# A change to a kernel

A Trainium2 kernel in Tile for eight cores. Each change is traced through the code before it is run; then its result is given, and at the end why.

## The inputs

From the reference program:

~~~python
D_MODEL = 1024
BATCH = 1
SEQ = 256
DEPTH = 2
DN_HEADS = 4
DN_DK = 128
DN_DV = 128
DN_CONV = 4
DN_CHUNK = 64
DN_WIDTH = DN_HEADS * DN_DV
POOL_WINDOWS = (2, 4, 8, 16)
POOL_GROUP = 128
POOL_WIDTH = POOL_GROUP * len(POOL_WINDOWS)
SA_HEADS = 4
SA_HEAD_DIM = 128
SA_WIDTH = SA_HEADS * SA_HEAD_DIM
IDX_HEADS = 4
IDX_DIM = 64
TOPK_MAX = 256
Q_BLOCK = 128
ROPE_THETA = 10000.0
NORM_EPS = 1e-6
N_BRANCH = 3
BRANCH_WIDTH = 512
SPLIT_SIZES = (DN_WIDTH, DN_WIDTH, DN_WIDTH, DN_WIDTH, DN_HEADS, DN_HEADS,
               POOL_WIDTH, POOL_WIDTH,
               SA_WIDTH, SA_WIDTH, SA_WIDTH, SA_WIDTH, IDX_HEADS * IDX_DIM, IDX_DIM, IDX_HEADS,
               N_BRANCH * D_MODEL)
IN_WIDTH = sum(SPLIT_SIZES)
kernel_name = 'hybrid_deltanet_pool_dsa'
_drawn_inputs = setup_float32
def setup_float32(seed: int = 0) -> dict:
    key = jax.random.key(0)
    ks = jax.random.split(key, 16)
    f32 = jnp.float32
    x = jax.random.normal(ks[0], (BATCH, SEQ, D_MODEL), f32)
    norm_g = 1.0 + 0.02 * jax.random.normal(ks[1], (DEPTH, D_MODEL), f32)
    w_in = jax.random.normal(ks[2], (DEPTH, D_MODEL, IN_WIDTH), f32) * D_MODEL ** -0.5
    gate_b = 0.02 * jax.random.normal(ks[3], (DEPTH, N_BRANCH, D_MODEL), f32)
    conv_w = jax.random.normal(ks[4], (DEPTH, DN_CONV, 3 * DN_WIDTH), f32) * DN_CONV ** -0.5
    a_log = jnp.log(jax.random.uniform(ks[5], (DEPTH, DN_HEADS), f32, minval=1.0, maxval=16.0))
    dt = jnp.exp(jax.random.uniform(ks[6], (DEPTH, DN_HEADS), f32, minval=float(np.log(1e-3)), maxval=float(np.log(1e-1))))
    dt_bias = dt + jnp.log(-jnp.expm1(-dt))
    dn_onorm = 1.0 + 0.02 * jax.random.normal(ks[7], (DEPTH, DN_DV), f32)
    pool_w = jax.random.normal(ks[8], (DEPTH, len(POOL_WINDOWS), POOL_GROUP, POOL_GROUP), f32) * POOL_GROUP ** -0.5
    pool_scale = 1.0 + 0.1 * jax.random.normal(ks[9], (DEPTH, POOL_WIDTH), f32)
    q_norm = 1.0 + 0.02 * jax.random.normal(ks[10], (DEPTH, SA_HEAD_DIM), f32)
    k_norm = 1.0 + 0.02 * jax.random.normal(ks[11], (DEPTH, SA_HEAD_DIM), f32)
    w_branch = jax.random.normal(ks[12], (DEPTH, N_BRANCH, BRANCH_WIDTH, D_MODEL), f32) * BRANCH_WIDTH ** -0.5
    w_out = jax.random.normal(ks[13], (DEPTH, D_MODEL, D_MODEL), f32) * D_MODEL ** -0.5
    return {'x': x, 'norm_g': norm_g, 'w_in': w_in, 'gate_b': gate_b, 'conv_w': conv_w,
            'a_log': a_log, 'dt_bias': dt_bias, 'dn_onorm': dn_onorm, 'pool_w': pool_w,
            'pool_scale': pool_scale, 'q_norm': q_norm, 'k_norm': k_norm,
            'w_branch': w_branch, 'w_out': w_out}
def setup_float32(seed=0):
    import zlib
    import numpy as np
    out = dict(_drawn_inputs(seed))
    spreads = {}
    factors = {'gate_b': 8.0, 'dn_onorm': 6.107, 'q_norm': 8.0, 'k_norm': 8.0}
    for name, (base, spread) in spreads.items():
        noise = np.random.default_rng([zlib.crc32(name.encode()), seed]).standard_normal(out[name].shape)
        drawn = base * np.exp(spread * noise) if base else spread * noise
        out[name] = jnp.asarray(drawn.astype(out[name].dtype))
    for name, factor in factors.items():
        out[name] = (out[name] * factor).astype(out[name].dtype)
    return out
def setup_inputs():
    return {k: jnp.asarray(v).astype(jnp.bfloat16) for k, v in setup_float32(0).items()}
~~~

## The kernel

This version passes the check below. Parts that the changes do not touch are left out, as marked.

~~~python
import contextlib
import numpy as np
import ml_dtypes
from concourse import mybir
import concourse.bass as bass
ACT = mybir.ActivationFunctionType
ALU = mybir.AluOpType
AX = mybir.AxisListType
F32 = mybir.dt.float32
BF = mybir.dt.bfloat16
GROUPS = [list(range(8))]
T = 256
EPS = 1e-6
NEG = -1e30
KOFF = 1e30
NF = 1152
ORDERED = {mybir.EngineType.PE, mybir.EngineType.Activation, mybir.EngineType.DVE, mybir.EngineType.Pool}
STAGES = ((1, 2), (2, 8), (8, 32), (32, 128))
def input_shard_spec():
    return {}
def make_consts():
    bf = ml_dtypes.bfloat16
# ... lines 23 to 31 left out
    def rope(d):
        inv = 10000.0 ** (-np.arange(0, d, 2, dtype=np.float32) / d)
        a = np.arange(T, dtype=np.float32)[:, None] * inv.astype(np.float32)[None]
        f = lambda x: np.ascontiguousarray(x.reshape(2, 128, d // 2).transpose(1, 0, 2)).astype(np.float32)
        return np.stack([f(np.cos(a)), f(np.sin(a))], 2)
# ... lines 37 to 47 left out
def kernel(tc, ins, outs):
    nc = tc.nc
    out = outs[0]
    V, S, G, PE, SY = nc.vector, nc.scalar, nc.gpsimd, nc.tensor, nc.sync
    w_in, w_br, w_out = ins["w_in"], ins["w_branch"], ins["w_out"]
    cn = {k: nc.inline_tensor(np.ascontiguousarray(v), name="c_" + k) for k, v in make_consts().items()}
    with tc.sbuf_pool(name="keep", bufs=1) as kp, tc.sbuf_pool(name="work", bufs=2) as wp, \
            tc.psum_pool(name="ps", bufs=1) as pp:
        def bank(i, shape, dt=F32, name="p"):
            return pp.tile(shape, dt, name=name, tag=f"b{i}", bufs=1)
        cB = kp.tile([128, 5, 128], BF, name="cB")
        identb, neg = cB[:, 0, :], cB[:, 1:5, :]
        xt = kp.tile([128, 2, 1024], BF, name="xt")
# ... lines 61 to 65 left out
        grow = kp.tile([16, 128], BF, name="grow")
        S.dma_start(out=grow[:], in_=ins["norm_g"].rearrange("l (k p) -> (l k) p", p=128))
        warm = kp.tile([1, 1], F32, name="warm")
        G.memset(warm[:], 0.0)
        S.activation(warm[:], warm[:], ACT.Tanh)
        rows = kp.tile([50, 128], BF, name="rows")
        V.memset(rows[0:18, :], 0.0)
        def load_rows():
            SY.dma_start(out=rows[18:24, :], in_=ins["gate_b"][:, :, bass.ds(pid * 128, 128)].rearrange("l n p -> (l n) p"))
            SY.dma_start(out=rows[24:26, :], in_=ins["pool_scale"][:, bass.ds(h * 128, 128)])
# ... lines 76 to 78 left out
        cF = kp.tile([128, NF], F32, name="cF")
# ... lines 80 to 83 left out
        alb = kp.tile([128, 2, 2, 4], BF, name="alb")
        onehot = kp.tile([128, 4], F32, name="onehot")
        G.dma_start(out=alb[:, 0], in_=ins["a_log"][:, :].partition_broadcast(128))
        G.dma_start(out=alb[:, 1], in_=ins["dt_bias"][:, :].partition_broadcast(128))
        G.dma_start(out=onehot[:], in_=cn["onehot"][bass.ds(h, 1), :, :].rearrange("o p s -> p (o s)"))
        onesf = kp.tile([128, 128], F32, name="onesf")
        V.memset(onesf[:], 1.0)
        onesb = kp.tile([128, 1], BF, name="onesb")
        V.memset(onesb[:], 1.0)
        mhalf = kp.tile([128, 4], F32, name="mhalf")
        V.memset(mhalf[:], -0.5)
        phalf = kp.tile([128, 4], F32, name="phalf")
        V.memset(phalf[:], 0.5)
        payB = kp.tile([128, T], BF, name="payB")
        G.memset(payB[:], 0.0)
        W = []
        for l in range(2):
            d = {}
            d["main"] = [kp.tile([128, 8, 128], BF, name=f"wm{l}_{i}") for i in range(4)]
            d["ext"] = kp.tile([128, 8, 324], BF, name=f"we{l}")
            d["u"] = kp.tile([128, 8, 128], BF, name=f"wu{l}", tag="wu")
            d["zp"] = kp.tile([128, 8, 128], BF, name=f"wz{l}", tag="wz")
            d["gate"] = [kp.tile([128, 8, 128], BF, name=f"wg{l}_{i}") for i in range(3)]
            d["br"] = kp.tile([128, 12, 128], BF, name=f"wb{l}")
            d["out"] = kp.tile([128, 8, 128], BF, name=f"wo{l}")
            d["poolw"] = kp.tile([128, 128], BF, name=f"wp{l}")
            W.append(d)
        poolm = kp.tile([128, 2, T], BF, name="poolm")
        qkn = kp.tile([128, 2, 2, 128], BF, name="qkn")
        onr = kp.tile([128, 2, 128], BF, name="onr")
        r = pid // 4
        def wload(dst, l, col, n, eng=SY):
            eng.dma_start(out=dst, in_=w_in[l, :, bass.ds(col, n)].rearrange("(k p) c -> p k c", p=128))
# ... lines 117 to 130 left out
        def load_pool(l):
            d = W[l]
            if l == 0:
                SY.dma_start(out=poolm[:], in_=cn["poolm"][bass.ds(h, 1), :, :, :].rearrange("o p s t -> p (o s) t"))
            wload(d["u"][:], l, 2056 + h * 128, 128)
            wload(d["zp"][:], l, 2568 + h * 128, 128)
            SY.dma_start(out=d["poolw"][:], in_=ins["pool_w"][l, bass.ds(h, 1), :, :].rearrange("o p c -> p (o c)"))
        def load_gates(l):
            for n in range(3):
                wload(W[l]["gate"][n][:], l, 5452 + n * 1024 + pid * 128, 128)
        def load_tail(l):
            d = W[l]
            SY.dma_start(out=d["br"][:], in_=w_br[l, :, :, bass.ds(pid * 128, 128)].rearrange("n (k p) c -> p (n k) c", p=128))
            SY.dma_start(out=d["out"][:], in_=w_out[l, :, bass.ds(pid * 128, 128)].rearrange("(k p) c -> p k c", p=128))
# ... lines 145 to 148 left out
        x_own = kp.tile([128, 2, 128], BF, name="x_own")
        SY.dma_start(out=x_own[:], in_=ins["x"][0, :, bass.ds(pid * 128, 128)].rearrange("(t p) c -> p t c", p=128))
        load_main(1)
        cmb = kp.tile([128, 128], BF, name="cmb")
        gk = kp.tile([128, 16], F32, name="gk")
        colv = kp.tile([128, 50], F32, name="colv")
        gb = kp.tile([128, 6], F32, name="gb")
        psh = kp.tile([128, 2], F32, name="psh")
        on5 = kp.tile([128, 2, 128], F32, name="on5")
        jk0 = kp.tile([128, 1024], BF, name="jk0")
        jk1 = kp.tile([128, 1024], BF, name="jk1")
        wz = kp.tile([128, 512], BF, name="wzero")
        V.memset(wz[:], 0.0)
        idb2 = kp.tile([128, 128], BF, name="idb2")
        G.tensor_scalar(idb2[:], identb, 2.0, None, ALU.mult)
        pat = "R p f -> S p R f"
        buf = lambda nm, shp, dt: kp.tile(shp, dt, name=nm)
        xhi = [kp.tile([128, 8, T], BF, name="xhi0")]
        xlo = [kp.tile([128, 8, T], BF, name="xlo0")]
        xss = buf("xss", [128, 8, 2], F32)
        ssx = [buf(f"ssx{l}", [128, 2], F32) for l in range(2)]
        def keep_warm(n, bk, src=None):
            pw = bank(bk, [128, 512], F32, "pw")
            src = wz[:] if src is None else src
            for _ in range(n):
                PE.matmul(pw[:, 0:src.shape[-1]], src[:, 0:128], src, start=True, stop=True)
# ... lines 175 to 200 left out
        def last_lo(xf):
            for k in (6, 7):
                G.tensor_tensor(xlo[0][:, k, :], xf[:, k - 6, :], xhi[0][:, k, :], ALU.subtract)
        def columns_mm(bk):
            pcol = bank(bk, [128, 50], BF, "pcol")
            PE.transpose(pcol[:], rows[:], cB[0:50, 0, 0:50])
            return pcol
        def columns_ev(pcol):
            V.tensor_copy(colv[:], pcol[:])
            V.tensor_scalar(gb[:], colv[:, 18:24], 0.5, None, ALU.mult)
            V.tensor_scalar(psh[:], colv[:, 24:26], 0.5, None, ALU.mult)
        for l in range(2):
            d = W[l]
            L = f"_{l}"
            k1 = lambda nm, shp, dt: kp.tile(shp, dt, name=nm + L, tag=nm)
            xh, xl = xhi[0], xlo[0]
            rstd = k1("rstd", [128, 2], F32)
            rstdb = k1("rstdb", [128, T], F32)
            payA = k1("payA", [128, T], BF)
            yA = kp.tile([128, 8, T], BF, name=f"yA{l}", tag="yA")
            yB = kp.tile([128, 8, T], BF, name=f"yB{l}", tag="yB")
            tg = k1("tg", [128, 3, T], F32)
            def mk_rstd():
                if l == 1:
                    V.tensor_reduce(ssx[1][:], xss[:].rearrange("p k t -> p t k"), AX.X, ALU.add)
                ms = k1("ms", [128, 2], F32)
                V.tensor_scalar(ms[:], ssx[l][:], 1.0 / 1024, EPS, ALU.mult, ALU.add)
                G.tensor_tensor(rstd[:], ms[:], mhalf[:, 0:2], ALU.pow)
                if l == 1:
                    G.tensor_copy(yB[:, 0, 0:2], rstd[:])
            def bcast_rows(ps, col):
                for t in range(2):
                    PE.matmul(ps[:, t * 128:(t + 1) * 128], col[:, t:t + 1].to_broadcast([128, 128]), identf,
                              start=True, stop=True)
            def chan(ps, wblk):
                for k in range(8):
                    PE.matmul(ps, wblk[:, k, :], xh[:, k, :], start=(k == 0), stop=(k == 7))
            def tok(ps, wsl, t, lo=False):
                n = 16 if lo else 8
                for i in range(n):
                    s_ = xh if i < 8 else xl
                    PE.matmul(ps, s_[:, i % 8, t * 128:(t + 1) * 128], wsl(i % 8), start=(i == 0), stop=(i == n - 1))
            def silu2(dst, src, shape, nm):
                th = wp.tile(shape, F32, name="th" + nm)
                S.activation(th[:], src, ACT.Tanh, scale=0.5)
                V.scalar_tensor_tensor(dst, th[:], 1.0, src, ALU.add, ALU.mult)
            def mk_cdiag(ll, cd=None, which=(1, 0, 2), eng=G):
                cd = cd or kp.tile([128, 3, 4, 128], BF, name=f"cdiag{ll}")
                for i in which:
                    for j in range(4):
                        c0 = 26 + i * 8 + ll * 4 + j
                        eng.tensor_scalar(cd[:, i, j, :], identb, colv[:, c0:c0 + 1], None, ALU.mult)
                return cd
            def dn_head():
                if l == 0:
                    first_x(False, None, mk_rstd)
                cdiag = kp.tile([128, 3, 4, 128], BF, name="cdiag0") if l == 0 else cds[0]
# ... lines 258 to 273 left out
                if l == 1:
                    chan(pvv[:], d["main"][2])
                bcast_rows(prb[:], rstd)
                if l == 0:
                    chan(pvv[:], d["main"][2])
                S.copy(rstdb[:], prb[:])
                oh = onehot[:].unsqueeze(1)
                aed = k1("aed", [128, 2, 4], F32)
                V.tensor_tensor(aed[:], alb[:, :, l, :], oh.to_broadcast([128, 2, 4]), ALU.mult)
                aeh = k1("aeh", [128, 2], F32)
                V.tensor_reduce(aeh[:], aed[:], AX.X, ALU.add)
# ... lines 285 to 291 left out
                nea2 = k1("nea2", [128, 2], F32)
                V.tensor_scalar(nea2[:], nea[:].to_broadcast([128, 2]), -1.0, None, ALU.mult)
                sba = k1("sba", [128, 4, 4], F32)
                V.tensor_tensor(sba[:], pba[:].rearrange("p t (j h) -> p (t j) h", h=4), oh.to_broadcast([128, 4, 4]), ALU.mult)
                ba = k1("ba", [128, 2, 2], F32)
                V.tensor_reduce(ba[:].rearrange("p t j -> p (t j)"), sba[:], AX.X, ALU.add)
                V.tensor_tensor(ba[:], ba[:], rstd[:].unsqueeze(2).to_broadcast([128, 2, 2]), ALU.mult)
                yv = k1("yv", [128, 2], F32)
                V.tensor_scalar(yv[:], ba[:, :, 1], aeh[:, 1:2], None, ALU.add)
# ... lines 301 to 313 left out
                def conv_mm(i, bk):
                    pc = bank(bk, [128, T], F32, "pc")
                    for j in range(4):
                        PE.matmul(pc[:], cdiag[:, i, j, :], xc[i][:, 1 + j:1 + j + T], start=(j == 0), stop=(j == 3))
                    return pc
                def conv_act(i, pc):
                    silu2(act[i][:], pc[:], [128, T], f"c{i}")
# ... lines 321 to 358 left out
                def mk_lm(n, eng):
                    eng.tensor_tensor(Lm[n][:], Lg[:], neg[:, n:n + 1, :].to_broadcast([128, 2, 128]), ALU.mult)
                def ev(t, which, ps, nm):
                    o = wp.tile([128, 128], BF, name=f"{nm}{t}")
                    if (t + which) % 2 == 0:
                        S.copy(o[:], ps[:])
                    else:
                        V.tensor_copy(o[:], ps[:])
                    return o
                E, ET = [None, None], [None, None]
# ... lines 369 to 377 left out
                th2 = wp.tile([128, T], F32, name="thc2")
                S.activation(th2[:], pc2[:], ACT.Tanh, scale=0.5)
                for t in range(2):
                    e0 = wp.tile([128, 128], BF, name=f"E{t}")
# ... lines 382 to 389 left out
            def dn():
                with tc.manual_schedule(engines=ORDERED):
                    dn_tail(*dn_head())
            def dn_tail(act, nk, av, ik, DT0, DT1, Lm, ev, E, ET, conv_mm):
                kT, qT = act[1], act[0]
                N, NT, P, Q = [None] * 2, [None] * 2, [None] * 2, [None] * 2
                tb = lambda t, i: bank(2 + 2 * t + i, [128, 128], F32, "pch")
                def step_a(n):
                    for t in range(2):
                        pa, pb = tb(t, 0), tb(t, 1)
                        PE.matmul(pb[:], Lm[n][:, t, :], ET[t][:], start=True, stop=True)
                        PE.matmul(pa[:], ET[t][:], Lm[n][:, t, :], start=True, stop=True)
                        NT[t], N[t] = ev(t, 0, pb, "NT"), ev(t, 1, pa, "N")
                def step_b():
                    for t in range(2):
                        pa, pb = tb(t, 0), tb(t, 1)
                        PE.matmul(pa[:], identb, E[t][:], start=True, stop=False)
                        PE.matmul(pa[:], NT[t][:], E[t][:], start=False, stop=True)
                        PE.matmul(pb[:], identb, identb, start=True, stop=False)
                        PE.matmul(pb[:], N[t][:], NT[t][:], start=False, stop=True)
                        P[t], Q[t] = ev(t, 0, pa, "P"), ev(t, 1, pb, "Q")
                def step_c(last):
                    for t in range(2):
                        pa = tb(t, 0)
                        PE.matmul(pa[:], Q[t][:], P[t][:], start=True, stop=True)
                        if not last:
                            pb = tb(t, 1)
                            PE.matmul(pb[:], P[t][:], Q[t][:], start=True, stop=True)
                        E[t] = ev(t, 0, pa, "E")
                        if not last:
                            ET[t] = ev(t, 1, pb, "ET")
                def silu_tail(dst, th_, src):
                    V.scalar_tensor_tensor(dst, th_, 1.0, src, ALU.add, ALU.mult)
                def tokp(ps, w, t, k0, k1_):
                    for k in range(k0, k1_):
                        PE.matmul(ps, xh[:, k, t * 128:(t + 1) * 128], w[:, k, :], start=(k == 0), stop=(k == 7))
                def chanp(ps, w, k0, k1_):
                    for k in range(k0, k1_):
                        PE.matmul(ps, w[:, k, :], xh[:, k, :], start=(k == 0), stop=(k == 7))
                pgs = [None] * 3
                def gate_part(n, k0, k1_):
                    if k0 == 0:
                        pgs[n] = bank((7, 6, 0)[n], [128, T], F32, "pg")
                    chanp(pgs[n][:], d["gate"][n], k0, k1_)
                def gate_ev(n):
                    V.tensor_tensor(tg[:, n, :], pgs[n][:], rstdb[:], ALU.mult)
# ... lines 436 to 440 left out
                th0 = wp.tile([128, T], F32, name="thc0")
# ... lines 442 to 476 left out
                for t in range(2):
                    S.activation(ut[:, t, :], pu[:, t, :], ACT.Copy, scale=rstd[:, t:t + 1])
                tokp(pzz[:, 0, :], d["main"][3], 0, 4, 8)
                step_a(3)
# ... lines 481 to 484 left out
                chanp(pzp[:], d["zp"], 0, 2)
                step_c(True)
                zz = k1("zz", [128, 2, 128], F32)
                for t in range(2):
                    S.activation(zz[:, t, :], pzz[:, t, :], ACT.Copy, scale=rstd[:, t:t + 1])
                chanp(pzp[:], d["zp"], 2, 4)
                pz = bank(2, [128, 128], F32, "pz")
                PE.matmul(pz[:], E[0][:], b[:, 0, :], start=True, stop=True)
                chanp(pzp[:], d["zp"], 4, 8)
                z = [k1(f"z{t}", [128, 128], BF) for t in range(2)]
                yo = k1("yo", [128, 2, 128], BF)
                so = [k1(f"so{t}", [128, 1], F32) for t in range(2)]
                ro = [k1(f"ro{t}", [128, 1], F32) for t in range(2)]
                zzo = k1("zzo", [128, 2, 128], F32)
                zs = k1("zs", [128, 2, 128], F32)
                zps = k1("zps", [128, T], F32)
                zp = k1("zp", [128, T], F32)
                thz = k1("thdz", [128, 2, 128], F32)
                S.activation(thz[:], zz[:], ACT.Tanh, scale=0.5)
                V.tensor_copy(z[0][:], pz[:])
                V.tensor_tensor(zp[:], pzp[:], rstdb[:], ALU.mult)
                G.tensor_tensor(zzo[:], zz[:], on5[:, l:l + 1, :].to_broadcast([128, 2, 128]), ALU.mult)
                pr = bank(3, [128, 128], F32, "pr")
                PE.matmul(pr[:], A21[:], z[0][:], start=True, stop=True)
                po1 = bank(4, [128, 128], F32, "po1")
                PE.matmul(po1[:], A0[:, 128:256], z[0][:], start=True, stop=False)
                po0 = bank(5, [128, 128], F32, "po0")
                PE.matmul(po0[:], A0[:, 0:128], z[0][:], start=True, stop=True)
                r2 = k1("r2", [128, 128], BF)
                V.scalar_tensor_tensor(r2[:], pr[:], -1.0, b[:, 1, :], ALU.mult, ALU.add)
                ppl = bank(1, [128, T], F32, "ppl")
                for t in range(2):
                    PE.matmul(ppl[:], ut[:, t, :], poolm[:, t, :], start=(t == 0), stop=(t == 1))
                gate_part(0, 0, 4)
                thp = k1("thp", [128, T], F32)
                junk = wp.tile([128, 128], F32, name="junk")
                S.activation(junk[:], po0[:], ACT.Square, accum_out=so[0][:])
                pld = k1("pld", [128, T], BF)
                S.copy(pld[:], ppl[:])
                S.activation(thp[:], zp[:], ACT.Tanh, scale=0.5)
                pz2 = bank(2, [128, 128], F32, "pz2")
                PE.matmul(pz2[:], E[1][:], r2[:], start=True, stop=True)
                V.tensor_copy(z[1][:], pz2[:])
                V.scalar_tensor_tensor(zs[:], thz[:], 1.0, zzo[:], ALU.add, ALU.mult)
                def norm(t):
                    V.scalar_tensor_tensor(so[t][:], so[t][:], 1.0 / 128, nq[:, t:t + 1], ALU.mult, ALU.add)
                    G.tensor_tensor(ro[t][:], so[t][:], mhalf[:, 0:1], ALU.pow)
                def emit(t, po, bk):
                    V.scalar_tensor_tensor(yo[:, t, :], po[:], ro[t][:], zs[:, t, :], ALU.mult, ALU.mult)
                    pt = bank(bk, [128, 128], BF, "pty")
                    PE.transpose(pt[:], yo[:, t, :], identb)
                    return pt
                norm(0)
                gate_part(0, 4, 6)
                pmx = bank(1, [128, T], F32, "pmx")
                PE.matmul(pmx[:], d["poolw"][:], pld[:], start=True, stop=True)
                PE.matmul(po1[:], A1[:], z[1][:], start=False, stop=True)
                silu_tail(zps[:], thp[:], zp[:])
                gate_part(0, 6, 8)
                gate_part(1, 0, 8)
                S.activation(junk[:], po1[:], ACT.Square, accum_out=so[1][:])
                norm(1)
                V.scalar_tensor_tensor(payB[:], pmx[:], psh[:, l:l + 1], zps[:], ALU.mult, ALU.mult)
                pt0 = emit(0, po0, 2)
                S.copy(payA[:, 0:128], pt0[:])
                gate_ev(0)
                gate_part(2, 0, 4)
                pt1 = emit(1, po1, 3)
                gate_ev(1)
                gate_part(2, 4, 8)
                V.tensor_copy(payA[:, 128:256], pt1[:])
                gate_ev(2)
            def mk_rope(ll):
                r = []
                for i in range(2):
                    c_ = kp.tile([128, 2, 4, 64], F32, name=f"rg{ll}_{i}")
                    for t in range(2):
                        G.tensor_tensor(c_[:, t], qkn[:, ll].rearrange("p i (a b) -> p (i a) b", a=2),
                                        ropea[:, t, i:i + 1, :].to_broadcast([128, 4, 64]), ALU.mult)
                    r.append(c_)
                return r
            def sa():
                with tc.manual_schedule(engines=ORDERED):
                    sa_body()
            def sa_body():
                if l == 0:
                    first_x(True, tg, mk_rstd)
                    last_lo(tg)
                sc = 128.0 ** -0.5
                rot = [k1(f"rot{t}", [128, 6, 64], F32) for t in range(2)]
                sidx = [k1(f"sidx{t}", [128, 324], F32) for t in range(2)]
                iT = [k1(f"iT{t}", [128, 3, 128], F32) for t in range(2)]
                qkT = k1("qkT", [128, 2, T], F32)
                vt = k1("vt", [128, 2, 128], BF)
                cm = [cm1[:, 128:256], cm1]
                cur = [k1(f"cur{t}", [128, 128 * (t + 1)], F32) for t in range(2)]
                pi = [bank(t, [128, 324], F32, "pi") for t in range(2)]
                for k in range(8):
                    for t in range(2):
                        PE.matmul(pi[t][:], xh[:, k, t * 128:(t + 1) * 128], d["ext"][:, k, 0:324], start=(k == 0), stop=False)
                for t in range(2):
                    for k in range(8):
                        PE.matmul(pi[t][:], xl[:, k, t * 128:(t + 1) * 128], d["ext"][:, k, 0:324], start=False, stop=(k == 7))
                for t in range(2):
                    S.activation(sidx[t][:], pi[t][:], ACT.Copy, scale=rstd[:, t:t + 1])
                prb = bank(5, [128, T], F32, "prb")
                bcast_rows(prb[:], rstd)
                pcol = columns_mm(6) if l == 0 else None
                pq = [bank((2, 7)[t], [128, 2, 128], F32, "pqk") for t in range(2)]
                proj = lambda t, i: tok(pq[t][:, i, :], lambda k: d["main"][i][:, k, :], t, lo=True)
                for t in range(2):
                    xv = sidx[t][:, 0:320].rearrange("p (a i) -> p a i", i=32)
                    m1 = wp.tile([128, 10, 32], F32, name="m1")
                    m2 = wp.tile([128, 10, 32], F32, name="m2")
                    cb = lambda i: ropei[:, t, i:i + 1, :].to_broadcast([128, 10, 32])
                    V.tensor_tensor(m1[:], xv, cb(0), ALU.mult)
                    (G if t else V).tensor_tensor(m2[:], xv, cb(1), ALU.mult)
                    v1 = m1[:].rearrange("p (a b) i -> p a b i", b=2)
                    v2 = m2[:].rearrange("p (a b) i -> p a b i", b=2)
                    V.tensor_tensor(rot[t][:, 0:5, 0:32], v1[:, :, 0, :], v2[:, :, 1, :], ALU.subtract)
                    V.tensor_tensor(rot[t][:, 0:5, 32:64], v1[:, :, 1, :], v2[:, :, 0, :], ALU.add)
                    pt = bank(3 + t, [128, 3, 128], F32, "pti")
                    for i in range(2):
                        PE.transpose(pt[:, i, :], rot[t][:, 2 * i:2 * i + 2, :].rearrange("p a b -> p (a b)"), identf)
                    if t == 0:
                        S.copy(rstdb[:], prb[:])
                    S.copy(rot[t][:, 5, :], rot[t][:, 4, :])
                    PE.transpose(pt[:, 2, :], rot[t][:, 4:6, :].rearrange("p a b -> p (a b)"), identf)
                    S.copy(iT[t][:], pt[:])
                    if t == 0:
                        proj(0, 1)
                if l == 0:
                    columns_ev(pcol)
                    G.tensor_copy(cmb[:], cm1[:, 128:256])
                rg = mk_rope(l)
                rl = [k1(f"rl{t}", [128, 4, 128 * (t + 1)], F32) for t in range(2)]
                pds = []
                for t in range(2):
                    n = 128 * (t + 1)
                    pds.append([bank((5, 6, 0, 1)[t * 2 + e], [128, 2, n], F32, "pd") for e in range(2)])
                    for e in range(2):
                        lo = e * 64
                        for g_ in range(2):
                            for s_ in range(t + 1):
                                PE.matmul(pds[t][e][:, g_, s_ * 128:(s_ + 1) * 128], iT[t][lo:lo + 64, g_, :], iT[s_][lo:lo + 64, 2, :],
                                          start=True, stop=True)
                for e in range(2):
                    S.activation(rl[0][:].rearrange("p (g e) n -> p e g n", e=2)[:, e], pds[0][e][:], ACT.Relu)
                for e in range(2):
                    for g_ in range(2):
                        S.activation(rl[1][:, 2 * g_ + e, :], pds[1][e][:, g_, :], ACT.Relu)
                m8 = [k1(f"m8{t}", [128, 8], F32) for t in range(2)]
                sqs = k1("sqs", [128, 4], F32)
                rq = k1("rq", [128, 4], F32)
                def qk_pow(t):
                    c2 = slice(2 * t, 2 * t + 2)
                    G.tensor_scalar(sqs[:, c2], sqs[:, c2], 128.0 * EPS, None, ALU.add)
                    G.tensor_tensor(sqs[:, c2], sqs[:, c2], mhalf[:, 0:2], ALU.pow)
                def qk_scale(t):
                    c2 = slice(2 * t, 2 * t + 2)
                    V.scalar_tensor_tensor(rq[:, c2], sqs[:, c2], 128.0 ** 0.5, rstd[:, t:t + 1].to_broadcast([128, 2]), ALU.mult, ALU.mult)
                top = lambda t: V.max(m8[t][:], cur[t][:])
                drop = lambda t: V.match_replace(cur[t][:], m8[t][:], cur[t][:], -KOFF)
                jk = wp.tile([128, 128], F32, name="junk")
                def square(t, i):
                    S.activation(jk[:], pq[t][:, i, :], ACT.Square, scale=rstd[:, t:t + 1], accum_out=sqs[:, 2 * t + i:2 * t + i + 1])
                proj(0, 0)
                for i in (1, 0):
                    square(0, i)
                for t, hs in ((0, (0, 2, 1, 3)), (1, (0, 2, 1, 3))):
                    prev = cm[t]
                    for j, hh in enumerate(hs):
                        V.scalar_tensor_tensor(cur[t][:], rl[t][:, hh, :], sidx[t][:, 320 + hh:321 + hh], prev, ALU.mult, ALU.add)
                        prev = cur[t][:]
                        if t == 1 and j < 2:
                            (top, drop)[j](0)
                        if t == 1 and j == 2:
                            qk_pow(0)
                qk_scale(0)
                proj(1, 1)
                proj(1, 0)
                xns = [wp.tile([128, 2, 128], F32, name="xn") for _ in range(2)]
                rts = [wp.tile([128, 2, 128], F32, name="rt") for _ in range(2)]
                def unit(t):
                    for i in range(2):
                        S.activation(xns[t][:, i, :], pq[t][:, i, :], ACT.Copy, scale=rq[:, 2 * t + i:2 * t + i + 1])
                nm = [[wp.tile([128, 4, 64], F32, name=f"n{i}") for i in range(2)] for t in range(2)]
                def rope_a(t):
                    xv = xns[t][:].rearrange("p i (a b) -> p (i a) b", a=2)
                    for i in range(2):
                        G.tensor_tensor(nm[t][i][:], xv, rg[i][:, t], ALU.mult)
                def rope_b(t):
                    v1, v2 = [nm[t][i][:].rearrange("p (i a) b -> p i a b", a=2) for i in range(2)]
                    G.tensor_tensor(rts[t][:, :, 0:64], v1[:, :, 0, :], v2[:, :, 1, :], ALU.subtract)
                    G.tensor_tensor(rts[t][:, :, 64:128], v1[:, :, 1, :], v2[:, :, 0, :], ALU.add)
                unit(0)
                rope_a(0)
                for i in (1, 0):
                    square(1, i)
                qk_pow(1)
                rope_b(0)
                for rd in range(2):
                    top(1)
                    top(0)
                    if rd == 1:
                        qk_scale(1)
                    drop(1)
                    drop(0)
                unit(1)
                rope_a(1)
                rope_b(1)
                pv = bank(3, [128, 2, 128], F32, "pv")
                for tt in range(2):
                    tok(pv[:, tt, :], lambda k: d["main"][2][:, k, :], tt)
                pzc = bank(4, [128, T], F32, "pzc")
                chan(pzc[:], d["main"][3])
                for tt in range(2):
                    S.activation(vt[:, tt, :], pv[:, tt, :], ACT.Copy, scale=rstd[:, tt:tt + 1])
                zr = k1("zr", [128, T], F32)
                S.copy(zr[:], pzc[:])
                def to_chan(t, bk):
                    pt = bank(bk, [128, 2, 128], F32, "ptq")
                    for i in range(2):
                        PE.transpose(pt[:, i, :], rts[t][:, i, :], identf)
                    S.copy(qkT[:, :, t * 128:(t + 1) * 128], pt[:])
                def gate_mm(n, bk):
                    pg = bank(bk, [128, T], F32, "pg")
                    chan(pg[:], d["gate"][n])
                    return pg
                grs, gzs = [None] * 3, [None] * 3
                def gate_copy(n, pg):
                    grs[n] = k1(f"gr{n}", [128, T], F32)
                    S.copy(grs[n][:], pg[:])
                def gate_mul(n):
                    G.tensor_tensor(tg[:, n, :], grs[n][:], rstdb[:], ALU.mult)
                lgc = [k1(f"lgc{t}", [128, 128 * (t + 1)], F32) for t in range(2)]
                def logits(t, bk):
                    n = 128 * (t + 1)
                    pl = bank(bk, [128, n], F32, "pl")
                    PE.matmul(pl[:], qkT[:, 0, t * 128:(t + 1) * 128], qkT[:, 1, 0:n], start=True, stop=False, skip_group_check=True)
                    PE.matmul(pl[:, n - 128:n], identb, cmb[:], start=False, stop=True, skip_group_check=True)
                    return pl
                zc = k1("zc", [128, T], F32)
                th = k1("thz", [128, T], F32)
                zcs = k1("zcs", [128, T], F32)
                zc = k1("zc", [128, T], F32)
                th = k1("thz", [128, T], F32)
                zcs = k1("zcs", [128, T], F32)
                for n, bk in ((0, 5), (1, 6), (2, 0)):
                    gate_copy(n, gate_mm(n, bk))
                to_chan(0, 1)
                to_chan(1, 3)
                pls = [logits(t, (2, 7)[t]) for t in range(2)]
                for t in range(2):
                    S.activation(lgc[t][:], pls[t][:], ACT.Copy, scale=sc)
                G.tensor_tensor(zc[:], zr[:], rstdb[:], ALU.mult)
                S.activation(th[:], zc[:], ACT.Tanh, scale=0.5)
                gate_mul(0)
                gate_mul(1)
                G.tensor_tensor(zcs[:], th[:], zc[:], ALU.mult)
                G.tensor_tensor(zcs[:], zcs[:], zc[:], ALU.add)
                gate_mul(2)
                nl = [k1(f"nl{t}", [128, 128 * (t + 1)], F32) for t in range(2)]
                pe_ = [k1(f"pe{t}", [128, 128 * (t + 1)], BF) for t in range(2)]
                mn = k1("mn", [128, 2], F32)
                rs = k1("rs", [128, 2], F32)
                pT_ = [k1(f"pT{t}", [128, t + 1, 128], BF) for t in range(2)]
                scores = lambda t: V.scalar_tensor_tensor(nl[t][:], cur[t][:], KOFF, lgc[t][:], ALU.add, ALU.subtract)
                low = lambda t: V.tensor_reduce(mn[:, t:t + 1], nl[t][:], AX.X, ALU.min)
                expo = lambda t: S.activation(pe_[t][:], nl[t][:], ACT.Exp, bias=mn[:, t:t + 1], scale=-1.0, accum_out=rs[:, t:t + 1])
                for rd in range(2, 8):
                    top(1)
                    (top if rd < 7 else scores)(0)
                    drop(1)
                    (drop if rd < 7 else low)(0)
                scores(1)
                low(1)
                expo(0)
                expo(1)
                for t in (0, 1):
                    V.reciprocal(rs[:, t:t + 1], rs[:, t:t + 1])
                    V.tensor_scalar(pe_[t][:], pe_[t][:], rs[:, t:t + 1], None, ALU.mult)
                for t in (0, 1):
                    pts = [bank((3, 4, 1)[t + k], [128, 128], BF, "tpp") for k in range(t + 1)]
                    for k in range(t + 1):
                        PE.transpose(pts[k][:], pe_[t][:, k * 128:(k + 1) * 128], identb)
                    for k in range(t + 1):
                        if k == 0:
                            S.copy(pT_[t][:, k, :], pts[k][:])
                        else:
                            V.tensor_copy(pT_[t][:, k, :], pts[k][:])
                for t in (0, 1):
                    pav = bank(5 + t, [128, 128], F32, "pav")
                    for k in range(t + 1):
                        PE.matmul(pav[:], vt[:, k, :], pT_[t][:, k, :], start=(k == 0), stop=(k == t))
                    V.scalar_tensor_tensor(payA[:, t * 128:(t + 1) * 128], pav[:], 0.5, zcs[:, t * 128:(t + 1) * 128], ALU.mult, ALU.mult)
            if l == 0:
                cds = []
            else:
                mk_rstd()
            with tc.If(pid < 4, preferred_fallthrough_block=(l == 0), label=f"arm{l}") as cmp:
                dn()
            with cmp.Else():
                sa()
            post = tc.manual_schedule(engines={mybir.EngineType.PE, mybir.EngineType.Activation, mybir.EngineType.DVE})
            post.__enter__()
            if l == 0:
                gch = kp.tile([128, 1], F32, name="gch")
                V.tensor_scalar(gch[:], gk[:, bass.ds(pid + 8, 1)], 0.5, None, ALU.mult)
            with tc.collective(replica_groups=GROUPS, shared_outs=[yB[:], yA[:]], sems=2) as cc:
                ib = cc.remote_dma_broadcast_einops(yB[:], payB[:], remote_sem=cc.sems[0], repeat=pat)
                ia = cc.remote_dma_broadcast_einops(yA[:], payA[:], remote_sem=cc.sems[1], repeat=pat)
                for n in (1, 0, 2):
                    S.activation(tg[:, n, :], tg[:, n, :], ACT.Tanh, bias=gb[:, l * 3 + n:l * 3 + n + 1], scale=0.5)
                if l == 0:
                    keep_warm(7, 7)
                    PE.addr_align(256, offset=20, max_nops=0)
                cc.wait_inc(cc.sems[0], ib, acquire=[yB[:]])
                cc.wait_inc(cc.sems[1], ia, acquire=[yA[:]])
            pay_m = k1("pay_m", [128, T], BF)
            tmp = [None] * 3
            for n in (1, 0, 2):
                pm = bank(n, [128, T], F32, "pm")
                for k in range(4):
                    rhs = (yA[:, k, :], yB[:, k, :], yA[:, 4 + k, :])[n]
                    PE.matmul(pm[:], d["br"][:, n * 4 + k, :], rhs, start=(k == 0), stop=(k == 3))
                tmp[n] = wp.tile([128, T], F32, name=f"tm{n}")
                V.scalar_tensor_tensor(tmp[n][:], tg[:, n, :], 1.0, pm[:], ALU.add, ALU.mult)
                if n == 1 and l == 1:
                    keep_warm(3, 7)
                if n == 0:
                    macc = k1("macc", [128, T], F32)
                    V.tensor_tensor(macc[:], tmp[0][:], tmp[1][:], ALU.add)
            V.tensor_tensor(pay_m[:], macc[:], tmp[2][:], ALU.add)
            mT = kp.tile([128, 8, T], BF, name=f"mT{l}", tag="mT")
            with tc.collective(replica_groups=GROUPS, shared_outs=[mT[:]], sems=1) as cc:
                im = cc.remote_dma_broadcast_einops(mT[:], pay_m[:], remote_sem=cc.sems[0], repeat=pat)
                keep_warm(10, 7)
                if l == 0:
                    cds.append(mk_cdiag(1, eng=V))
                cc.wait_inc(cc.sems[0], im, acquire=[mT[:]])
            if l == 0:
                px = bank(3, [128, T], F32, "px")
                for t in range(2):
                    PE.matmul(px[:, t * 128:(t + 1) * 128], x_own[:, t, :], idb2[:], start=(t == 0), stop=False,
                              skip_group_check=True)
                for k in range(8):
                    PE.matmul(px[:], d["out"][:, k, :], mT[:, k, :], start=False, stop=(k == 7), skip_group_check=True)
                pxt = [bank(4 + t, [128, 128], F32, "pxt") for t in range(2)]
                for t in range(2):
                    PE.matmul(pxt[t][:], idb2[:], x_own[:, t, :], start=True, stop=False)
                    for k in range(8):
                        PE.matmul(pxt[t][:], mT[:, k, t * 128:(t + 1) * 128], d["out"][:, k, :], start=False, stop=(k == 7))
                pay_hi = kp.tile([128, T], BF, name="pay_hi")
                V.tensor_scalar(pay_hi[:], px[:], gch[:], None, ALU.mult)
                pay_ss = kp.tile([128, 2], F32, name="pay_ss")
                for t in range(2):
                    S.activation(jk0[:, 0:128], pxt[t][:], ACT.Square, scale=0.5, accum_out=pay_ss[:, t:t + 1])
                pay_lo = kp.tile([128, T], BF, name="pay_lo")
                V.scalar_tensor_tensor(pay_lo[:], px[:], gch[:], pay_hi[:], ALU.mult, ALU.subtract)
                xresT = kp.tile([128, 2, 128], F32, name="xresT")
                for t in range(2):
                    S.activation(xresT[:, t, :], pxt[t][:], ACT.Copy, scale=0.5)
                with tc.collective(replica_groups=GROUPS, shared_outs=[xhi[0][:], xss[:], xlo[0][:]], sems=3) as cc:
                    i0 = cc.remote_dma_broadcast_einops(xhi[0][:], pay_hi[:], remote_sem=cc.sems[0], repeat=pat)
                    i1 = cc.remote_dma_broadcast_einops(xss[:], pay_ss[:], remote_sem=cc.sems[1], repeat=pat)
                    i2 = cc.remote_dma_broadcast_einops(xlo[0][:], pay_lo[:], remote_sem=cc.sems[2], repeat=pat)
                    keep_warm(7, 6)
                    cc.wait_inc(cc.sems[0], i0, acquire=[xhi[0][:]])
                    cc.wait_inc(cc.sems[1], i1, acquire=[xss[:]])
                    cc.wait_inc(cc.sems[2], i2, acquire=[xlo[0][:]])
                post.__exit__(None, None, None)
                marker = kp.tile([128, 8, 2], F32, name="marker")
                with tc.manual_schedule(engines={mybir.EngineType.SP}):
                    SY.dma_start(out=marker[:], in_=xss[:])
                    for i in (0, 3):
                        wload(W[1]["main"][i][:], 1, i * 512 + h * 128 + r * 3080, 128)
                    load_pool(1)
                    load_gates(1)
                    load_tail(1)
            else:
                pay_o = [kp.tile([128, 128], BF, name=f"pay_o{t}") for t in range(2)]
                og = [kp.tile([128, 8, 128], BF, name=f"og{t}") for t in range(2)]
                for t in range(2):
                    px = bank(3 + t, [128, 128], F32, "px")
                    for k in range(8):
                        PE.matmul(px[:], mT[:, k, t * 128:(t + 1) * 128], d["out"][:, k, :], start=(k == 0), stop=(k == 7))
                    V.scalar_tensor_tensor(pay_o[t][:], px[:], 0.5, xresT[:, t, :], ALU.mult, ALU.add)
                with tc.collective(replica_groups=GROUPS, shared_outs=[og[0][:], og[1][:]], sems=2) as cc:
                    io = [cc.remote_dma_broadcast_einops(og[t][:], pay_o[t][:], remote_sem=cc.sems[t], repeat=pat)
                          for t in range(2)]
                    for t in range(2):
                        cc.wait_inc(cc.sems[t], io[t], acquire=[og[t][:]])
                for t, eng in ((0, SY), (1, S)):
                    eng.dma_start(out=out[0, t * 128:(t + 1) * 128, :].rearrange("p (r c) -> p r c", r=8), in_=og[t][:])
                post.__exit__(None, None, None)
~~~

## The check

Each version is built for the chip and then run in the instruction-level simulator with its race detector on. The run must end, and the outputs must be finite and agree with the reference within bounds. A version can fail by a data race, a semaphore race, a deadlock, NaN or inf, wrong values, a read of memory that it has not written, or a refusal by the build. The simulator fills memory that was never written with NaN and refuses most reads of bytes that still belong to an earlier tile. Tile gives a tile its slot at its first write; tiles of one tag take their slots in the order in which the code first writes them, while other ready work may be reordered; a deadlock over slots is found when the kernel is built.

## Change 1, to the kernel above

~~~diff
--- before.py
+++ after.py
@@ -682,12 +682,11 @@
                 for i in (1, 0):
                     square(1, i)
                 qk_pow(1)
+                G.scalar_tensor_tensor(rq[:, 2:4], sqs[:, 2:4], 128.0 ** 0.5, rstd[:, 1:2].to_broadcast([128, 2]), ALU.mult, ALU.mult)
                 rope_b(0)
                 for rd in range(2):
                     top(1)
                     top(0)
-                    if rd == 1:
-                        qk_scale(1)
                     drop(1)
                     drop(0)
                 unit(1)
~~~

### Trace

1. The diff, hunk by hunk.
   - Added, after `qk_pow(1)`: `G.scalar_tensor_tensor(rq[:, 2:4], sqs[:, 2:4], 128.0 ** 0.5, rstd[:, 1:2].to_broadcast([128, 2]), ALU.mult, ALU.mult)`. It touches three F32 SBUF tiles (`rq`, `sqs`, `rstd`) on GpSimd.
   - Removed, in the `for rd in range(2)` loop: `if rd == 1: qk_scale(1)`, a VectorE instruction with the same output and inputs.
   - No tag, bank, semaphore or shape changes.

2. Arithmetic. `qk_scale(1)` has `c2 = slice(2, 4)` and computes `sqs[:, 2:4] * 128.0 ** 0.5 * rstd[:, 1:2]` into `rq[:, 2:4]`. The new line has the same columns, immediate, broadcast and two multiplies in the same order. The value is unchanged if the instruction runs. `qk_scale(0)` still writes `rq[:, 0:2]` on VectorE.

3. Who writes `sqs[:, 2:4]` before the new read?
   - `square(1, 1)` and `square(1, 0)` write columns 3 and 2 through `accum_out` on ScalarE.
   - `qk_pow(1)` then adds `128.0 * EPS` and raises to `mhalf[:, 0:2]`, both on GpSimd and in place.
   - The new line comes next on GpSimd. The Trainium skill (GPSIMD Engine Reference) warns that consecutive Pool instructions are no barrier between Q7 cores. Here each core reads only the partitions it wrote, and the RAW edge on `sqs` is tracked by Tile as well. That closes the stale-read question.

4. Who writes `rstd[:, 1:2]`? `G.tensor_tensor(rstd[:], ms[:], mhalf[:, 0:2], ALU.pow)` in `mk_rstd` does, passed to `first_x` for `l == 0` (partly left out) and called before the `tc.If` for `l == 1`. The printed `sa_body` already reads `rstd[:, t:t + 1]` as the scale for `sidx`, long before this point. Closed.

5. Who reads `rq[:, 2:4]`? `unit(1)` does: `S.activation(xns[1][:, i, :], pq[1][:, i, :], ACT.Copy, scale=rq[:, 2 + i:3 + i])`.
   - It stands after the `rd` loop, so the write still precedes it in program order, now as a GpSimd-to-ScalarE edge.
   - `unit(0)` reads columns 0 and 1, disjoint bytes. Even if tracking were by whole tile, the new write would only wait for `unit(0)`, which is issued earlier and depends on `qk_scale(0)`, earlier still. No race follows.

6. Can the move form a cycle under `manual_schedule(engines=ORDERED)`, where Pool keeps code order?
   - GpSimd order is `rope_a(0)`, `qk_pow(1)`, new line, `rope_b(0)`, then `rope_a(1)`.
   - The new line waits on `square(1, i)`, which wait on `proj(1, i)` on the tensor engine. `qk_pow(1)` already waits on those squares.
   - No wait points at an instruction behind the new line. On VectorE the loop becomes `top(1)`, `top(0)`, `drop(1)`, `drop(0)` twice, and those use `m8` and `cur` alone. No cycle.

7. Do the removed waits matter? `qk_scale(1)` made VectorE wait for `qk_pow(1)`. Nothing later on VectorE in the loop reads `sqs` or `rq`, and Tile derives the remaining edges itself. Slots are unaffected, since `rq` already received its first write in `qk_scale(0)`.

8. Memory legality. All operands are SBUF, so the ban on GpSimd touching PSUM is not met. The starts, columns 2 and 1 of F32 tiles, are 4-byte aligned. All operands start at partition 0. A zero-step broadcast on the last dimension stays inside the row.

9. Is the instruction legal on GpSimd? The Trainium skill's GPSIMD page discusses `tensor_tensor`, `iota`, `memset` and `tensor_copy`; it does not say whether `scalar_tensor_tensor` runs there. The page on VectorE names `scalar_tensor_tensor` among the instructions checked for VectorE's SBUF operands.
   - The printed code points one way. Every `scalar_tensor_tensor` in it is on `V`; `G` carries `tensor_tensor`, `tensor_scalar`, `tensor_copy`, `memset` and DMAs.
   - More telling, `G.tensor_tensor(zcs[:], th[:], zc[:], ALU.mult)` followed by `G.tensor_tensor(zcs[:], zcs[:], zc[:], ALU.add)` spends two Pool instructions on what `silu_tail` does in one `V.scalar_tensor_tensor(dst, th_, 1.0, src, ALU.add, ALU.mult)`.
   - Such a split fits an engine without the fused form. It is not proof, because speed could also explain it. The question stays open and leans toward refusal.

10. Weighing. Data, ordering, values and slots all close: steps 2 to 7 find the same bytes written before `unit(1)` reads them. The one thing left open is the fused three-operand opcode on Pool, used nowhere else in the printed code and avoided where it would have fitted. If the engine lacks it, the build stops before any simulation, on every schedule. The forecast is a refusal by the build, with a sizeable chance that the opcode is accepted and the version passes.

Verdict before the run: the build refuses it (chance of passing: 36 in 100).

### Result

The version was refused by the build.

~~~text
ValueError: I-1026: Engine Pool is invalid for TensorScalarPtr instruction. Must be DVE. A scalar_tensor_tensor runs only on the Vector engine (DVE), and the compiler refuses the program. Use nc.vector.scalar_tensor_tensor
~~~

## Trying a fix

Step 9 found this fault: the message's `scalar_tensor_tensor` on Pool, refused under I-1026 as `TensorScalarPtr`, is the added `G.scalar_tensor_tensor` line. A repair must split it into the `tensor_scalar` and `tensor_tensor` forms that `qk_pow` already uses on `G`. No other printed `G` line has the fused form.

~~~diff
--- before.py
+++ after.py
@@ -683,5 +683,6 @@
                     square(1, i)
                 qk_pow(1)
-                G.scalar_tensor_tensor(rq[:, 2:4], sqs[:, 2:4], 128.0 ** 0.5, rstd[:, 1:2].to_broadcast([128, 2]), ALU.mult, ALU.mult)
+                G.tensor_scalar(sqs[:, 2:4], sqs[:, 2:4], 128.0 ** 0.5, None, ALU.mult)
+                G.tensor_tensor(rq[:, 2:4], sqs[:, 2:4], rstd[:, 1:2].to_broadcast([128, 2]), ALU.mult)
                 rope_b(0)
                 for rd in range(2):
~~~

The two lines multiply by `128.0 ** 0.5` and then by `rstd[:, 1:2]`, in the old order and in F32, and both precede `unit(1)`. Columns 2 and 3 of `sqs` have no later reader, so scaling them in place loses nothing, and no tile is added. The new risk is a last-dimension broadcast in a `G.tensor_tensor`, which no printed Pool line shows. It is small, so a pass is likely. Chance of passing: 92 in 100.

The patched version passed the check.

The run confirms that both new Pool lines build, the last-dimension broadcast included, and that the values agree; the patched version was not run on a chip. The patch cures the fault and keeps the product on `G`, giving up only the single fused instruction. "A repair must split it" is too strong: the split is enough, but the message itself names another repair, the same instruction on `nc.vector`, which would take back the move to `G`.

## Why change 1 failed

The rule comes from the message: a `scalar_tensor_tensor` is built for VectorE alone, so the engine decides, whatever the operands, order or memory. Before the change `qk_scale(1)` computed the same product on `V`, where the form is accepted, and that choice protected it. `qk_scale(0)` still does so for columns 0 and 1.

On a chip. The build refuses this version, so no program exists and nothing reaches a chip.

The trace in hindsight. Step 9 holds and decided the case. It inferred from the printed uses, and from the `zcs` pair set against `silu_tail`, that GpSimd might lack the form, and marked this "not proof"; the message settles the doubt. The trace named no second fault. The patched version writes `rq[:, 2:4]` where the change put it, between `qk_pow(1)` and `unit(1)`, so its pass agrees with steps 2 to 7, with one more in-place write of `sqs[:, 2:4]` on Pool; the failing version itself was not run. Step 4 leaned for `l == 0` on `first_x`, whose calls alone are printed, but closed on the earlier printed reads of `rstd`.

To carry over. When an instruction is moved from VectorE to GpSimd, check first that this exact form exists there: `scalar_tensor_tensor` is VectorE only, while a `tensor_scalar` with an immediate followed by a `tensor_tensor` with a broadcast input was accepted on GpSimd here.
